# A change to a kernel

A Trainium2 kernel in Tile. Each change is traced through the code before it is run; then its result is given, and at the end why.

## The inputs

From the reference program:

~~~python
D_MODEL = 2048
BATCH = 1
SEQ = 256
DEPTH = 1
HEAD_DIM = 128
FOX_HEADS = D_MODEL // (2 * HEAD_DIM)
GDN_HEADS = D_MODEL // (2 * HEAD_DIM)
FOX_W = FOX_HEADS * HEAD_DIM
GDN_W = GDN_HEADS * HEAD_DIM
MIX_W = FOX_W + GDN_W
CONV_W = 4
GDN_CHUNK = 64
Q_BLOCK = 128
D_FF = 256 * ((8 * D_MODEL // 3 + 255) // 256)
N_MOD = 9
MACARON_W = 0.5
EPS = 1e-6
_SIZES = [FOX_W, FOX_W, FOX_W, FOX_HEADS,
          3 * GDN_W, GDN_HEADS, GDN_HEADS, GDN_W]
IN_W = sum(_SIZES)
SPLIT_IDX = tuple(int(v) for v in np.cumsum(_SIZES)[:-1])
kernel_name = "hybrid_fox_gdn_macaron_adaln"
_drawn_inputs = setup_inputs
def setup_inputs(seed: int = 0) -> dict:
    key = jax.random.key(seed)
    ks = jax.random.split(key, 20)
    nrm = lambda k, shape, s: jax.random.normal(k, shape, jnp.float32) * s
    x = nrm(ks[0], (BATCH, SEQ, D_MODEL), 1.0)
    c = nrm(ks[1], (BATCH, D_MODEL), 1.0)
    ada_w = nrm(ks[2], (DEPTH, D_MODEL, N_MOD * D_MODEL), 0.5 * D_MODEL ** -0.5)
    ada_b = nrm(ks[3], (DEPTH, N_MOD * D_MODEL), 0.1)
    norm_g = 1.0 + nrm(ks[4], (DEPTH, 3, D_MODEL), 0.1)
    ffn_w_gate = nrm(ks[5], (DEPTH, 2, D_MODEL, D_FF), D_MODEL ** -0.5)
    ffn_w_up = nrm(ks[6], (DEPTH, 2, D_MODEL, D_FF), D_MODEL ** -0.5)
    ffn_w_down = nrm(ks[7], (DEPTH, 2, D_FF, D_MODEL), D_FF ** -0.5)
    w_in = nrm(ks[8], (DEPTH, D_MODEL, IN_W), D_MODEL ** -0.5)
    w_out = nrm(ks[9], (DEPTH, MIX_W, D_MODEL), MIX_W ** -0.5)
    fox_f_bias = 3.0 + nrm(ks[10], (DEPTH, FOX_HEADS), 0.5)
    fox_out_norm = 1.0 + nrm(ks[11], (DEPTH, HEAD_DIM), 0.1)
    gdn_conv = nrm(ks[12], (DEPTH, CONV_W, 3 * GDN_W), CONV_W ** -0.5)
    gdn_A_log = jnp.log(jax.random.uniform(ks[13], (DEPTH, GDN_HEADS), jnp.float32, 1.0, 16.0))
    dt = jnp.exp(jax.random.uniform(ks[14], (DEPTH, GDN_HEADS), jnp.float32,
                                    math.log(1e-3), math.log(1e-1)))
    gdn_dt_bias = dt + jnp.log(-jnp.expm1(-dt))
    gdn_out_norm = 1.0 + nrm(ks[15], (DEPTH, HEAD_DIM), 0.1)
    final_norm = 1.0 + nrm(ks[16], (D_MODEL,), 0.1)
    return {"x": x, "c": c, "ada_w": ada_w, "ada_b": ada_b, "norm_g": norm_g,
            "ffn_w_gate": ffn_w_gate, "ffn_w_up": ffn_w_up, "ffn_w_down": ffn_w_down,
            "w_in": w_in, "w_out": w_out, "fox_f_bias": fox_f_bias, "fox_out_norm": fox_out_norm,
            "gdn_conv": gdn_conv, "gdn_A_log": gdn_A_log, "gdn_dt_bias": gdn_dt_bias,
            "gdn_out_norm": gdn_out_norm, "final_norm": final_norm}
def setup_inputs(seed=0):
    import zlib
    import numpy as np
    out = dict(_drawn_inputs(seed))
    spreads = {}
    factors = {'gdn_A_log': 3.438, 'gdn_out_norm': 4.043, 'fox_f_bias': 21.84, 'fox_out_norm': 2.692}
    for name, (base, spread) in spreads.items():
        noise = np.random.default_rng([zlib.crc32(name.encode()), seed]).standard_normal(out[name].shape)
        drawn = base * np.exp(spread * noise) if base else spread * noise
        out[name] = __import__('jax').numpy.asarray(drawn.astype(out[name].dtype))
    for name, factor in factors.items():
        out[name] = (out[name] * factor).astype(out[name].dtype)
    return out
~~~

## The kernel

This version passes the check below. Parts that the changes do not touch are left out, as marked.

~~~python
import math
from contextlib import ExitStack, nullcontext
import concourse.bass as bass
import concourse.tile as tile
from concourse import mybir
from concourse._compat import with_exitstack
F32 = mybir.dt.float32
F32R = mybir.dt.float32r
BF16 = mybir.dt.bfloat16
I32 = mybir.dt.int32
AF = mybir.ActivationFunctionType
ALU = mybir.AluOpType
PSUM = bass.MemoryType.PSUM
P = 128
D = 2048
T = 256
KD = D // P
FF = 5632
NF = FF // P
HALF = NF // 2
NH = 8
HD = 128
EPS = 1e-6
WB = 8
N_TILES = 5392
GR = 24
NEG = -1e30
PACE = (0.75,0.55)
N_BIG, N_GDN = 3, 3
TILE_US = 0.32
GAP = {"gdn": 1.2, "fox": 1.2}
POOL_EVERY = (2, 0, 0, 0)
ORDER = "G0 V0 G1 F0 G2 F1 G3 F2 G4 F3 G5 V1 G6 F4 G7 F5 F6 F7 Z4 Z5 Z6 Z7".split()
MAGIC = 0x5F3759DF
CST = {}
_n = 0
for _k, _w in (
    ("foxm", 384), ("mL", 128), ("mU", 128), ("lev", 6 * 128),
# ... lines 39 to 42 left out
N_CST = _n
COL = {}
_n = 0
for _k, _w in (
    ("adab", 9 * KD), ("normg", 3 * KD), ("fng", KD), ("conv", 24 * 4),
    ("foxn", 1), ("gdnn", 1), ("gbias", 1), ("alog", 1), ("ident", 128), ("ones", 128), ("eps", 1),
):
    COL[_k] = (_n, _w)
    _n += _w
N_COL = _n
class Stream:
    def __init__(self, nc, w, raw, hi, lo):
        self.nc, self.w, self.raw, self.hi, self.lo = nc, w, raw, hi, lo
        self.order = []
        self.h = self.l = self.last = None
        self.pace, self.owed, self.side = 0.0, 0.0, lambda: None
        self.pool_every = 0
        self.tc, self.hold, self.held = None, None, []
    def behind(self, later=True):
        if self.held and later:
            self.hold = self.held.pop(0)
        return nullcontext() if self.hold is None else self.tc.issue_after(self.hold)
    def next(self, mat, k, n, width=1):
        i = len(self.order)
        if i % WB == 0:
            nc = self.nc
            b = i // WB
            r = self.raw.tile([P, WB * P], F32, name="wraw")
            self.last = nc.sync.dma_start(r, self.w[b]).ins
            self.h = self.hi.tile([P, WB * P], F32R, name="whi")
            self.l = self.lo.tile([P, WB * P], F32R, name="wlo")
            nc.scalar.copy(self.h, r)
            eng = nc.gpsimd if self.pool_every and b % self.pool_every == 0 else nc.vector
            with self.behind():
                eng.tensor_tensor(self.l, r, self.h.bitcast(F32), ALU.subtract)
            self.owed += self.pace
            while self.owed >= 1.0:
                self.owed -= 1.0
                self.side()
        for d in range(width):
            self.order.append((mat, k, n + d))
        o = (i % WB) * P
        return self.h[:, o : o + width * P], self.l[:, o : o + width * P]
@with_exitstack
def layer_kernel(ctx: ExitStack, tc: tile.TileContext, xt, c, adaw, cols, cst, w, out, order, dbg=None):
    nc = tc.nc
    V, A, G, PE = nc.vector, nc.scalar, nc.gpsimd, nc.tensor
    keep = ctx.enter_context(tc.tile_pool(name="keep", bufs=1))
    raw = ctx.enter_context(tc.tile_pool(name="raw", bufs=3))
    hi = ctx.enter_context(tc.tile_pool(name="hi", bufs=3))
    lo = ctx.enter_context(tc.tile_pool(name="lo", bufs=3))
    adap = ctx.enter_context(tc.tile_pool(name="adap", bufs=3))
    tmp = ctx.enter_context(tc.tile_pool(name="tmp", bufs=2))
    tiny = ctx.enter_context(tc.tile_pool(name="tiny", bufs=2))
    big = ctx.enter_context(tc.tile_pool(name="big", bufs=N_BIG, space=PSUM))
    sml = ctx.enter_context(tc.tile_pool(name="sml", bufs=N_GDN, space=PSUM))
    sm2 = ctx.enter_context(tc.tile_pool(name="sm2", bufs=8 - N_BIG - N_GDN, space=PSUM))
    def psb(name="psb"):
        return big.tile([P, 512], F32, name=name, tag="psb")
    def pss(name="pss"):
        return sml.tile([P, 512], F32, name=name, tag="pss")
    def psf(name="psf"):
        return sm2.tile([P, 512], F32, name=name, tag="psf")
    def psn(i, name):
        i %= 8
        return psb(name) if i < N_BIG else pss(name) if i < N_BIG + N_GDN else psf(name)
    W = Stream(nc, w, raw, hi, lo)
    W.tc = tc
    x = keep.tile([P, KD, T], F32, name="x")
    cs = keep.tile([P, D], F32, name="cs")
    colt = keep.tile([P, N_COL], F32, name="colt")
    cstt = keep.tile([P, N_CST], F32, name="cstt")
    early = ExitStack()
    ep = early.enter_context(tc.tile_pool(name="early", bufs=1))
    crow = ep.tile([1, D], F32, name="crow")
    warm = ep.tile([P, 1], F32, name="warm")
    V.memset(warm, 0.0)
    A.activation(warm, warm, AF.Silu)
    nc.sync.dma_start(crow, c)
    nc.sync.dma_start(colt, cols)
    for q in range(4):
        nc.sync.dma_start(x[:, 4 * q : 4 * q + 4], xt[:, 4 * q : 4 * q + 4])
    def C(name, lo_=0, n=None):
        o, wd = CST[name]
        return cstt[:, o + lo_ : o + (wd if n is None else lo_ + n)]
    def L(name, lo_=0, n=None):
        o, wd = COL[name]
        return colt[:, o + lo_ : o + (wd if n is None else lo_ + n)]
    ident = L("ident")
    for q in range(4):
        sl = slice(q * 512, (q + 1) * 512)
        G.partition_broadcast(cs[:, sl], crow[:, sl])
        A.activation(cs[:, sl], cs[:, sl], AF.Silu)
    mod = keep.tile([P, 9 * KD], F32, name="mod")
    ada_seq = [(m, j) for j in range(KD) for m in (1, 0)]
    for m in (2, 3, 4, 5, 6, 7, 8):
        ada_seq += [(m, j) for j in range(KD)]
    ada_st = {"i": 0, "part": None}
    ada_done = {}
    def ada_half():
        i, half = divmod(ada_st["i"], 2)
        if i >= len(ada_seq):
            return
        ada_st["i"] += 1
        m, j = ada_seq[i]
        q = m * KD + j
        sl = slice(half * D // 2, (half + 1) * D // 2)
        t = adap.tile([P, D // 2], F32, name="adat")
        if W.last is None:
            nc.sync.dma_start(t, adaw[i, half])
        else:
            with tc.issue_after(W.last):
                nc.sync.dma_start(t, adaw[i, half])
        junk = tmp.tile([P, D // 2], BF16, name="junk", bufs=1)
        part = L("adab", q, 1) if half == 0 else ada_st["part"]
        to = tiny.tile([P, 1], F32, name="adah") if half == 0 else mod[:, q : q + 1]
        with W.behind(False):
            V.tensor_tensor_reduce(junk, t, cs[:, sl], 1.0, part, ALU.mult, ALU.add, to)
        ada_st["part"] = to
        if half == 1 and (m, j) in ada_done:
            ada_done[m, j]()
    def ada_need(m, j):
        while ada_st["i"] < 2 * (ada_seq.index((m, j)) + 1):
            ada_half()
    W.side = ada_half
    def rsqrt(v, n, name, eng=V, parts=P):
        y = tiny.tile([P, n], F32, name="rsy_" + name, tag="rsy" + name)
        a = tiny.tile([P, n], F32, name="rsa_" + name, tag="rsa" + name)
        hv = tiny.tile([P, n], F32, name="rsh_" + name, tag="rsh" + name)
        yi, ai = y.bitcast(I32), a.bitcast(I32)
        eng.tensor_scalar(hv, v, -0.5, None, ALU.mult)
        eng.tensor_scalar(ai, v.bitcast(I32), 1, None, ALU.logical_shift_right)
        eng.tensor_scalar(yi, ai, -1.0, float(MAGIC), ALU.mult, ALU.add)
        for _ in range(3):
            eng.tensor_tensor(a, y, y, ALU.mult)
            eng.tensor_tensor(a, a, hv, ALU.mult)
            if eng is V:
                eng.scalar_tensor_tensor(y, a, 1.5, y, ALU.add, ALU.mult)
            else:
                eng.tensor_scalar(a, a, 1.5, None, ALU.add)
                eng.tensor_tensor(y, y, a, ALU.mult)
        return y
    sqa = {"hold": None}
    def sqrt_table(after):
        d = tiny.tile([P, 1], F32, name="dummy")
        return A.activation(d, after, AF.Sqrt, scale=0.0)
    def sumsq_add(j):
        if j == 0:
            sqa["acc"] = tmp.tile([P, T], F32, name="sqacc", bufs=1)
            A.activation(sqa["acc"], x[:, j], AF.Square)
            return
        s = tmp.tile([P, T], F32, name="sq")
        A.activation(s, x[:, j], AF.Square)
        if j == KD - 1:
            sqa["last"] = s
        else:
            G.tensor_tensor(sqa["acc"], sqa["acc"], s, ALU.add)
    def norm_rstd(keep_row=False):
        ps = psf("nsum")
        for i, src in enumerate(("acc", "last")):
            for t in range(2):
                PE.matmul(ps[:, t * 2 : t * 2 + 2], sqa[src][:, t * P : (t + 1) * P], L("ones", 0, 2),
                          start=(i == 0 and t == 0), stop=(i == 1), skip_group_check=True)
        y = tiny.tile([P, 2], F32, name="nstd")
        hv = tiny.tile([P, 2], F32, name="nhv")
        ya = tiny.tile([P, 2], F32, name="nya")
        A.activation(y, ps[:, 0:4:2], AF.Sqrt, bias=L("eps"), scale=1.0 / D)
        V.tensor_scalar(hv, ps[:, 0:4:2], -0.5 / D, -0.5 * EPS, ALU.mult, ALU.add)
        V.reciprocal(y, y)
        V.tensor_tensor(ya, y, y, ALU.mult)
        V.tensor_tensor(ya, ya, hv, ALU.mult)
        V.scalar_tensor_tensor(y, ya, 1.5, y, ALU.add, ALU.mult)
        rb = tmp.tile([P, 2, P], F32, name="rb", bufs=1)
        pr = psf("nrow")
        for t in range(2):
            last = V.tensor_scalar(rb[:, t], L("ones"), y[:, t : t + 1], None, ALU.mult)
            PE.matmul(pr[:, t * P : (t + 1) * P], rb[:, t], ident, start=True, stop=True)
        W.held = ([None, sqa["hold"]] if sqa["hold"] is not None else []) + [last.ins]
        if not keep_row:
            return pr[:, :T]
        row = tmp.tile([P, T], F32, name="nrow", bufs=1)
        V.tensor_copy(row, pr[:, :T])
        return row
    hs = keep.tile([P, KD, 2, T], F32R, name="hs")
    def modulate_one(j, g1, sh, r):
        t = pt("ht")
        V.scalar_tensor_tensor(t, x[:, j], g1, r, ALU.mult, ALU.mult)
        if j % 2:
            A.activation(t, t, AF.Identity, bias=sh)
            A.copy(hs[:, j, 0], t)
            G.tensor_tensor(hs[:, j, 1], t, hs[:, j, 0].bitcast(F32), ALU.subtract)
        else:
            A.activation(hs[:, j, 0], t, AF.Identity, bias=sh)
            V.scalar_tensor_tensor(hs[:, j, 1], t, sh, hs[:, j, 0].bitcast(F32), ALU.add, ALU.subtract)
    def gains(which, m_sc, j, n):
        g1 = tiny.tile([P, n], F32, name="g1", tag=f"g1{n}")
        o = m_sc * KD + j
        V.scalar_tensor_tensor(g1, mod[:, o : o + n], 1.0, L("normg", which * KD + j, n), ALU.add, ALU.mult)
        return g1
    def modulate(which, m_sh, m_sc):
        ada_need(max(m_sh, m_sc), KD - 1)
        g1 = gains(which, m_sc, 0, KD)
        r = norm_rstd()
        for j in range(KD):
            modulate_one(j, g1[:, j : j + 1], mod[:, m_sh * KD + j : m_sh * KD + j + 1], r)
    def pt(name):
        return tmp.tile([P, T], F32, name=name, tag="pt", bufs=4)
    clock = {"now": 0.0}
    chains = {"gdn": [], "fox": []}
    due = {"gdn": 0.0, "fox": 0.0}
    def advance(kind):
        gap = next(chains[kind][0][1], None)
        if gap is None:
            chains[kind].pop(0)
            gap = 0.0
        due[kind] = clock["now"] + gap * GAP[kind]
    def tick(us):
        clock["now"] += us
        for kind in chains:
            if chains[kind] and clock["now"] >= due[kind]:
                advance(kind)
    def finish(kind, h):
        while chains[kind] and chains[kind][0][0] <= h:
            advance(kind)
    def start(kind, h, chain):
        if not chains[kind]:
            due[kind] = clock["now"] + GAP[kind]
        chains[kind].append((h, chain))
    def mm(ps, wt, act, first, last):
        PE.matmul(ps, wt[0], act.rearrange("p a t -> p (a t)"), start=first, stop=False)
        PE.matmul(ps[:, :T], wt[1], act[:, 0], start=False, stop=last)
    def merge(dst, ps, scale=None):
        t = tmp.tile([P, T], F32, name="mg", tag="pt", bufs=4)
        if scale is None:
            A.copy(t, ps[:, T:])
            V.tensor_add(dst, ps[:, :T], t)
        else:
            A.activation(t, ps[:, T:], AF.Copy, scale=scale)
            V.scalar_tensor_tensor(dst, ps[:, :T], scale, t, ALU.mult, ALU.add)
    def split(dst, src):
        A.copy(dst[:, 0], src)
        V.tensor_sub(dst[:, 1], src, dst[:, 0].bitcast(F32))
    def residual(ps, j, m_gt, half):
        ada_need(m_gt, j)
        g = mod[:, m_gt * KD + j : m_gt * KD + j + 1]
        if half:
            gh = tiny.tile([P, 1], F32, name="gh")
            V.tensor_scalar(gh, g, 0.5, None, ALU.mult)
            g = gh
        V.scalar_tensor_tensor(x[:, j], ps[:, :T], g, x[:, j], ALU.mult, ALU.add)
        i = V.scalar_tensor_tensor(x[:, j], ps[:, T:], g, x[:, j], ALU.mult, ALU.add)
        sqa["hold"] = i.ins
    def swi(tg, tu, hp):
        A.activation(tg, tg, AF.Silu)
        V.tensor_mul(tu, tu, tg)
        hd = hp.tile([P, 2, T], F32R, name="hid", tag="hid")
        split(hd, tu)
        return hd
    def gate_up(which, fs, group, hp):
        hids = []
        for grp in [fs[:group]] + [[f] for f in fs[group:]]:
            pg = {(f, m): psn(2 * i + (m == "u"), "p" + m) for i, f in enumerate(grp) for m in "gu"}
            todo = [(f, m, k) for f in grp for m in "gu" for k in range(KD)]
            if len(grp) > 1:
                todo = [(f, m, k) for k in range(KD) for f in grp for m in "gu"]
            for f, m, k in todo:
                mm(pg[f, m], W.next((m, which), k, f), hs[:, k], k == 0, k == KD - 1)
            for f in grp:
                tg, tu = pt("tg"), pt("tu")
                merge(tg, pg[f, "g"])
                merge(tu, pg[f, "u"])
                hids.append(swi(tg, tu, hp))
        return hids
    def gate_up_first(fs, hp):
        r = first_row
        for j in range(KD):
            ada_done[0, j] = lambda j=j: modulate_one(j, gains(0, 1, j, 1), mod[:, j : j + 1], r)
        ada_done[0, 0]()
        groups = [fs[:8], fs[8:16], fs[16:]]
        chunks = [(0, 4), (4, 10), (10, KD)]
        acc, hids = {}, []
        def three(ps, f, s, k, k0, k1):
            o = ps[:, s * T : (s + 1) * T]
            wh, wl = W.next(("gu"[s], 0), k, f)
            first, last = k == k0, k == k1 - 1
            skip = s == 1
            PE.matmul(o, wh, hs[:, k, 0], start=first and s == 0, stop=False, skip_group_check=skip)
            PE.matmul(o, wh, hs[:, k, 1], start=False, stop=False, skip_group_check=skip)
            PE.matmul(o, wl, hs[:, k, 0], start=False, stop=last, skip_group_check=skip)
        turn = [0]
        def bank():
            turn[0] += 1
            return psn(turn[0], "pgu")
        def evacuate(ps, f, ci):
            if ci == 0:
                acc[f] = hp.tile([P, 2 * T], F32, name="acc", tag="hid")
                A.copy(acc[f], ps)
            elif ci < len(chunks) - 1:
                V.tensor_add(acc[f], ps, acc[f])
            else:
                tg, tu = pt("tg"), pt("tu")
                V.tensor_add(tg, ps[:, :T], acc[f][:, :T])
                V.tensor_add(tu, ps[:, T:], acc[f][:, T:])
                hids.append(swi(tg, tu, hp))
        for ci, (k0, k1) in enumerate(chunks):
            for gi, grp in enumerate(groups):
                if gi == 0:
                    pb = {f: bank() for f in grp}
                    for k in range(k0, k1):
                        ada_need(0, k)
                        for f in grp:
                            for s in range(2):
                                three(pb[f], f, s, k, k0, k1)
                    for f in grp:
                        evacuate(pb[f], f, ci)
                else:
                    for f in grp:
                        pf = bank()
                        for k in range(k0, k1):
                            for s in range(2):
                                three(pf, f, s, k, k0, k1)
                        evacuate(pf, f, ci)
        return hids
    def ffn(which, m_sh, m_sc, m_gt):
        fs = list(range(NF))
        with tc.tile_pool(name=f"hid{which}", bufs=HALF + 4) as hp:
            for half in range(2):
                part = fs[half * HALF : (half + 1) * HALF]
                if which == 0 and half == 0:
                    hids = gate_up_first(part, hp)
                else:
                    if half == 0:
                        modulate(2 * which, m_sh, m_sc)
                    hids = gate_up(which, part, 2 if half == 0 else 1, hp)
                for j in range(KD):
                    ps = psb("pd")
                    for q, hd in enumerate(hids):
                        mm(ps, W.next(("d", which), part[q], j), hd, q == 0, q == HALF - 1)
                    residual(ps, j, m_gt, True)
                    if half == 1:
                        sumsq_add(j)
                        if j == KD - 4:
                            pace, W.pace = W.pace, 0.0
                        if j == KD // 2:
                            sqrt_table(x[:, j, :1])
                W.pace, W.pool_every = PACE[1], POOL_EVERY[1]
    xsq = ep.tile([P, KD, T], F32, name="xsq")
    for q in range(4):
        sl = slice(4 * q, 4 * q + 4)
        if q == 3:
            tc.keep_in_program_order(sqrt_table(cs[:, :1]))
        A.activation(xsq[:, sl], x[:, sl], AF.Square)
        if q:
            V.tensor_add(xsq[:, :4], xsq[:, :4], xsq[:, sl])
    W.hold = V.tensor_add(xsq[:, :2], xsq[:, :2], xsq[:, 2:4]).ins
    ada_half()
    ada_half()
    ada_half()
    ada_half()
    sqa["acc"], sqa["last"] = xsq[:, 0], xsq[:, 1]
    first_row = norm_rstd(keep_row=True)
    early.close()
    W.pace, W.pool_every = PACE[0], POOL_EVERY[0]
    if dbg is None or "ffn1" in dbg:
        ffn(0, 0, 1, 2)
    nc.sync.dma_start(cstt, cst)
    def mixer():
        modulate(1, 3, 4)
        mx = ExitStack()
        xd = mx.enter_context(tc.tile_pool(name="xd", bufs=1, space=bass.MemoryType.DRAM)).tile([P, KD, T], F32, name="xd")
        op = mx.enter_context(tc.tile_pool(name="op", bufs=1))
        gp = mx.enter_context(tc.tile_pool(name="gp", bufs=1))
        m1p = mx.enter_context(tc.tile_pool(name="m1p", bufs=1))
        m2p = mx.enter_context(tc.tile_pool(name="m2p", bufs=2))
        oh_ = [op.tile([P, 2, T], F32R, name=f"o{i}") for i in range(2 * NH)]
        R = slice(0, GR)
        for q in range(4):
            with tc.issue_after(W.last):
                nc.sync.dma_start(xd[:, 4 * q : 4 * q + 4], x[:, 4 * q : 4 * q + 4])
        def x_back(q):
            with tc.issue_after(W.last):
                nc.sync.dma_start(x[:, 4 * q : 4 * q + 4], xd[:, 4 * q : 4 * q + 4])
        def spare(slot, n=2):
            return x[:, slot : slot + n].rearrange("p a t -> p (a t)")
        def project(items):
            pp = [psn(i, "pp") for i in range(len(items))]
            todo = [(i, k) for k in range(KD) for i in range(len(items))]
            for i, k in todo:
                m, n = items[i]
                mm(pp[i], W.next(m, k, n), hs[:, k], k == 0, k == KD - 1)
                tick(TILE_US)
            return pp
        colS = gp.tile([P, 2, 4, GR], F32, name="colS")
        nbeg = gp.tile([P, 2, NH], F32, name="nbeg")
        nbt = gp.tile([P, 2, NH], F32, name="nbt")
        ng = gp.tile([P, 2, NH], F32, name="ng")
        rows = mx.enter_context(tc.tile_pool(name="rowd", bufs=1, space=bass.MemoryType.DRAM)).tile([2 * NH, T], F32, name="rows")
        def gates(ps):
            S, egl, bt, y, t0, ny, e, em = (x[:, j] for j in range(8, KD))
            A.copy(t0[R], ps[R, T:])
            V.tensor_add(y[R], ps[R, :T], t0[R])
            V.tensor_scalar(y[R], y[R], L("gbias")[R], C("sgn")[R], ALU.add, ALU.mult)
            V.scalar_tensor_tensor(ny[R], y[R], -1.0, y[R], ALU.mult, ALU.min)
            A.activation(e[R], ny[R], AF.Exp)
            V.tensor_scalar(em[R], y[R], 0.0, None, ALU.min)
            A.activation(em[R], em[R], AF.Exp)
            coef = tiny.tile([P, 1], F32, name="coef", bufs=1)
            tc.keep_in_program_order(A.activation(coef[R], L("alog")[R], AF.Exp))
            V.tensor_scalar(coef[R], coef[R], -1.0, None, ALU.mult)
            V.tensor_scalar(t0[R], e[R], 2.0, None, ALU.add)
            V.reciprocal(t0[R], t0[R])
            V.tensor_tensor(S[R], e[R], t0[R], ALU.mult)
            V.tensor_tensor(t0[R], S[R], S[R], ALU.mult)
            q = ny
            V.tensor_scalar(q[R], t0[R], 1.0 / 17.0, None, ALU.mult)
            for n in (15, 13, 11, 9, 7, 5, 3):
                V.scalar_tensor_tensor(q[R], q[R], 1.0 / n, t0[R], ALU.add, ALU.mult)
            V.scalar_tensor_tensor(q[R], q[R], 1.0, S[R], ALU.add, ALU.mult)
            V.tensor_scalar(y[R], y[R], 0.0, None, ALU.max)
            V.scalar_tensor_tensor(y[R], q[R], 2.0, y[R], ALU.mult, ALU.add)
            V.tensor_scalar(y[R], y[R], coef[R], None, ALU.mult)
            V.tensor_tensor_scan(S[R], C("rst")[R], y[R], 0.0, ALU.mult, ALU.add)
            nc.sync.dma_start(rows, S[: 2 * NH])
            Sc = S.rearrange("p (c t) -> p c t", c=4)
            V.tensor_sub(
                egl.rearrange("p (c t) -> p c t", c=4)[R],
                Sc[R, :, 63:64].to_broadcast([GR, 4, 64]), Sc[R])
            A.activation(y[R], S[R], AF.Exp)
            A.activation(egl[R], egl[R], AF.Exp)
            V.tensor_scalar(t0[R], e[R], 1.0, None, ALU.add)
            V.reciprocal(t0[R], t0[R])
            V.tensor_tensor(bt[R], em[R], t0[R], ALU.mult)
            yield 1.0
            pc = psf("pcol")
            pcv = pc[:, : 8 * GR].rearrange("p (t q r) -> p t q r", t=2, q=4)
            for t in range(2):
                for qi, src in enumerate((S, y, egl, bt)):
                    PE.transpose(pcv[:, t, qi], src[R, t * P : (t + 1) * P], ident[R, :GR])
            A.copy(colS, pcv)
            V.tensor_tensor(nbeg, colS[:, :, 3, 16:24], colS[:, :, 1, 8:16], ALU.mult)
            V.tensor_scalar(nbt, colS[:, :, 3, 16:24], -1.0, None, ALU.mult)
            V.tensor_scalar(ng, colS[:, :, 0, 8:16], -1.0, None, ALU.mult)
        def row_of(i, tag):
            rb = m2p.tile([P, T], F32, name="rw", tag="rw" + tag)
            with tc.issue_after(W.last):
                nc.sync.dma_start(rb, rows[i : i + 1].broadcast_to([P, T]))
            return rb
        bc = lambda c_: c_.unsqueeze(1).to_broadcast([P, 2, P])
        decs = {}
        def decay(h):
            gb = row_of(NH + h, "g")
            gbv = gb.rearrange("p (t j) -> p t j", t=2)
            dd = m2p.tile([P, 2, 2, P], F32, name="dec")
            G.tensor_tensor(dd[:, 0], bc(C("mL")), gbv, ALU.subtract)
            G.tensor_tensor(dd[:, 1], bc(C("mU")), gbv, ALU.add)
            for t in range(2):
                A.activation(dd[:, 0, t], dd[:, 0, t], AF.Exp, bias=colS[:, t, 0, NH + h : NH + h + 1])
                A.activation(dd[:, 1, t], dd[:, 1, t], AF.Exp, bias=ng[:, t, h : h + 1])
            A.activation(gb, gb, AF.Exp)
            decs[h] = (dd, gb)
        gq = {}
        Tms = [m1p.tile([P, 2, P], F32, name=f"Tm{i}") for i in range(2)]
        Ub = m1p.tile([P, 2, P], F32, name="Ub")
        for t_ in (Tms[1], Ub):
            G.memset(t_, 0.0)
        def conv_silu(ps, n, dst):
            pad = m2p.tile([P, T + 3], F32, name="pad")
            G.memset(pad[:, :3], 0.0)
            merge(pad[:, 3:], ps)
            cv = pt("cv")
            tap = lambda s: L("conv", 4 * n + s, 1)
            V.tensor_scalar(cv, pad[:, 0:T], tap(0), None, ALU.mult)
            for s in range(1, 4):
                V.scalar_tensor_tensor(cv, pad[:, s : s + T], tap(s), cv, ALU.mult, ALU.add)
            A.activation(dst, cv, AF.Silu)
        def gdn_in(h, pp):
            kq = m2p.tile([P, 2, T], F32, name="kq")
            vs = m1p.tile([P, T], F32, name="vs")
            for i, dst in ((1, kq[:, 0]), (0, kq[:, 1]), (2, vs)):
                conv_silu(pp[i], i * NH + h, dst)
            gq[h] = (kq, vs)
        def gdn_z(h):
            ps = project([("z", h)])[0]
            zs = m2p.tile([P, T], F32, name="zs")
            merge(zs, ps)
            A.activation(zs, zs, AF.Silu)
            gq[h] += (zs,)
        def gdn_out(h):
            og = gq[h][3]
            V.tensor_mul(og, og, gq[h][2])
            split(oh_[NH + h], og)
        def gdn(h):
            kq, vs = gq[h][:2]
            decay(h)
            yield 1.0
            pk = pss("pk")
            pq = pss("pqs")
            for t in range(2):
                sl = slice(t * P, (t + 1) * P)
                PE.transpose(pk[:, sl], kq[:, 0, sl], ident)
            for t in range(2):
                sl = slice(t * P, (t + 1) * P)
                PE.transpose(pk[:, T + t * P : T + (t + 1) * P], vs[:, sl], ident)
                PE.transpose(pq[:, sl], kq[:, 1, sl], ident)
            ssk = tiny.tile([P, 2], F32, name="ssk")
            r2 = tiny.tile([P, 2], F32, name="r2")
            nb2 = tiny.tile([P, 2], F32, name="nb2")
            ssq = tiny.tile([P, 2], F32, name="ssq", bufs=6)
            for t in range(2):
                j1 = tmp.tile([P, P], F32, name="j1")
                A.activation(j1, pk[:, t * P : (t + 1) * P], AF.Square, accum_out=ssk[:, t : t + 1])
            V.tensor_scalar(ssk, ssk, EPS, None, ALU.add)
            V.reciprocal(r2, ssk)
            V.tensor_tensor(nb2, nbt[:, :, h], r2, ALU.mult)
            dec, egb = decs.pop(h)
            Ln = m1p.tile([P, 2, P], F32, name="Ln")
            At = m1p.tile([P, 2, P], F32, name="At")
# ... lines 560 to 571 left out
            for l in range(1, 6):
                M = m1p.tile([P, 2, P], F32, name=f"M{l}")
                G.tensor_tensor(M, Ln, bc(C("lev", l * P, P)), ALU.mult)
                Ms.append(M)
            yield 1.0
            pu = pss("pu0")
            for t in range(2):
                PE.transpose(pu[:, t * P : (t + 1) * P], Tm[:, t], ident)
            U = m2p.tile([P, 2, 64], F32, name="U")
# ... lines 581 to 585 left out
            kbd = m1p.tile([P, 2, 2, P], F32, name="kbd")
            kb, kd = kbd[:, 0], kbd[:, 1]
            vb = m1p.tile([P, 2, P], F32, name="vb")
            for t in range(2):
                sl = slice(t * P, (t + 1) * P)
                A.activation(kd[:, t], pk[:, sl], AF.Copy, scale=colS[:, t, 2, NH + h : NH + h + 1])
                V.tensor_scalar(kb[:, t], pk[:, sl], r2[:, t : t + 1], nbeg[:, t, h : h + 1], ALU.mult, ALU.mult)
                V.tensor_scalar(vb[:, t], pk[:, T + t * P : T + (t + 1) * P], rk[:, t : t + 1],
                                colS[:, t, 3, 16 + h : 17 + h], ALU.mult, ALU.mult)
                j2 = tmp.tile([P, P], F32, name="j1")
                A.activation(j2, pq[:, sl], AF.Square, accum_out=ssq[:, t : t + 1])
            V.tensor_scalar(ssq, ssq, EPS, EPS * HD, ALU.add, ALU.mult)
            for l in range(1, 6):
                yield 1.0
                pz = pss("pz")
                for t in range(2):
                    PE.matmul(pz[:, t * 64 : (t + 1) * 64], Ms[l][:, t], U[:, t], start=True, stop=True)
                Z = m1p.tile([P, 2, 64], F32, name="Z")
                A.copy(Z.rearrange("p t i -> p (t i)"), pz[:, :P])
                yield 1.0
                pn = pss("pn")
                for t in range(2):
                    PE.matmul(pn[:, t * 64 : (t + 1) * 64], Tm[:, t], Z[:, t], start=True, stop=True)
                pnv = pn[:, :P].rearrange("p (t i) -> p t i", t=2)
                if l == 5:
# ... lines 611 to 613 left out
                U2 = m2p.tile([P, 2, 64], F32, name="U")
                V.tensor_tensor(U2, pnv, U, ALU.add)
                U = U2
                yield 1.0
                pu = pss("put")
                for t in range(2):
# ... lines 620 to 624 left out
            U = Ub
            wq = m1p.tile([P, 2, 4, 64], F32, name="wq")
# ... lines 627 to 634 left out
            u = m1p.tile([P, 2, P], F32, name="u")
            A.copy(u.rearrange("p t i -> p (t i)"), pu[:, :T])
            V.tensor_copy(wq[:, :, 0:4:3, :], pu[:, T:].rearrange("p (t c i) -> p t c i", t=2, c=2))
            vn = m1p.tile([P, 2, P], F32, name="vn")
            po = pss("po")
            st = None
            for c_ in range(4):
# ... lines 642 to 648 left out
                else:
                    PE.matmul(pc_, wq[:, t, 2 * ev : 2 * ev + 2].rearrange("p a i -> p (a i)"), st, start=True, stop=True)
                    V.tensor_sub(vn[r, t], u[r, t], pc_[r])
                    new = vn[r, t]
                    yield 1.0
                PE.matmul(pc_[ro], At[r, t, 64 * ev : 64 * ev + 64], new, start=(c_ == 0), stop=True,
                          skip_group_check=True)
                if c_ < 3:
                    pst = pss("pst")
                    PE.matmul(pst[:, :P], kd[r, t], new, start=True, stop=True)
                    s2 = m2p.tile([P, P], F32, name="st")
                    if c_ == 0:
                        V.tensor_copy(s2, pst[:, :P])
                    else:
                        V.scalar_tensor_tensor(s2, st, egb[:, 64 * c_ + 63 : 64 * c_ + 64], pst[:, :P], ALU.mult, ALU.add)
                    st = s2
            orw = m1p.tile([P, 2, P], F32, name="orw")
# ... lines 666 to 668 left out
            sso = tiny.tile([P, 2], F32, name="sso")
            for t in range(2):
                j1 = tmp.tile([P, P], F32, name="j1")
                A.activation(j1, orw[:, t], AF.Square, accum_out=sso[:, t : t + 1])
            V.scalar_tensor_tensor(sso, sso, 1.0 / HD, ssq, ALU.mult, ALU.add)
            ro_ = rsqrt(sso, 2, "o")
            for t in range(2):
                V.tensor_scalar(orw[:, t], orw[:, t], ro_[:, t : t + 1], None, ALU.mult)
            yield 3.0
            pt_ = pss("pot")
            for t in range(2):
                PE.transpose(pt_[:, t * P : (t + 1) * P], orw[:, t], ident)
            og = gp.tile([P, T], F32, name="og", bufs=4)
            A.activation(og, pt_[:, :T], AF.Copy, scale=L("gdnn"))
            if h < 4:
                gq[h] += (og,)
                gdn_out(h)
            else:
                gq[h] += (None, og)
        def fox(h, qk, vt):
            odd = h >= 4 and h % 2
            cb = row_of(h, "f")
            fm = m1p.tile([P, 384], F32, name="fm")
            for t, o, wd in ((0, 0, P), (1, P, T)):
                A.activation(fm[:, o : o + wd], cb[:, :wd], AF.Identity, bias=colS[:, t, 0, h : h + 1], scale=-1.0)
            G.tensor_tensor(fm, fm, C("foxm"), ALU.add)
            yield 1.0
            pl = psf("plog")
            for t, o, wd in ((0, 0, P), (1, P, T)):
                sl = slice(t * P, (t + 1) * P)
                PE.matmul(pl[:, o : o + wd], qk[:, 0, sl], qk[:, 1, :wd], start=True, stop=True)
            lg = spare(0 if odd else 12)[:, :384]
            mx_ = tiny.tile([P, 2], F32, name="fmx")
            zz = tiny.tile([P, 2], F32, name="fzz")
# ... lines 703 to 721 left out
            ss = tiny.tile([P, 2], F32, name="fss")
            for t in range(2):
                j1 = tmp.tile([P, P], F32, name="j1", tag="j1f")
# ... lines 725 to 728 left out
            on = m1p.tile([P, 2, P], F32, name="on")
# ... lines 730 to 735 left out
            og = m1p.tile([P, T], F32, name="fog")
            V.tensor_scalar(og, pf[:, :T], L("foxn"), None, ALU.mult)
            split(oh_[h], og)
        def fox_v(grp):
            pv = [psb("pv0"), psb("pv1")]
            for k in range(KD):
                wh, wl = W.next("vf", k, 4 * grp, 4)
                for t in range(2):
                    sl = slice(t * P, (t + 1) * P)
                    PE.matmul(pv[t], hs[:, k, 0, sl], wh, start=(k == 0), stop=False)
                    PE.matmul(pv[t], hs[:, k, 0, sl], wl, start=False, stop=False)
                    PE.matmul(pv[t], hs[:, k, 1, sl], wh, start=False, stop=(k == KD - 1))
                    tick(2 * TILE_US)
            vt = [spare(4 * grp), spare(4 * grp + 2)]
            for t in range(2):
                A.copy(vt[t], pv[t])
            return vt
        vts = {}
        def step(kind, h):
            if kind == "G":
                items = [("qkv", h), ("qkv", NH + h), ("qkv", 2 * NH + h)]
                if h == 0:
                    pp = project([("gt", 0)] + items)
                    pgt = pp.pop(0)
                else:
                    pp = [project([i])[0] for i in (items[1], items[0], items[2])]
                    pp = [pp[1], pp[0], pp[2]]
                finish("gdn", h - 2)
                gdn_in(h, pp)
                if h == 0:
                    start("gdn", -1, gates(pgt))
                if h < 4:
                    gdn_z(h)
                start("gdn", h, gdn(h))
            elif kind == "Z":
                finish("gdn", h)
                zps = gq.pop(h)
                og = zps[3]
                gq[h] = zps[:2]
                gdn_z(h)
                gq[h] += (og,)
                gdn_out(h)
            elif kind == "V":
                vts[h] = fox_v(h)
            else:
                pp = [project([(m, h)])[0] for m in ("qf", "kf")]
                finish("fox", h - 1)
                qk = spare(8 + 2 * (h % 2)).rearrange("p (a t) -> p a t", a=2)
                for i in range(2):
                    merge(qk[:, i], pp[i], scale=1.0 / math.sqrt(HD) if i == 0 else None)
                start("fox", h, fox(h, qk, vts[h // 4]))
        for kind, h in ORDER:
            step(kind, int(h))
# ... lines 789 to 806 left out
    def final():
        o = [fin.tile([P, 4, T], F32, name="o4") for _ in range(KD // 4)]
# ... lines 809 to 821 left out
    fin = ctx.enter_context(tc.tile_pool(name="fin", bufs=4))
# ... lines 823 to 826 left out
    def put(name, v):
        o, wd = CST[name]
        a[:, o : o + wd] = np.asarray(v, np.float32).reshape(P, wd)
# ... lines 830 to 849 left out
    def put(name, m):
        o, wd = COL[name]
        a[: m.shape[0], o : o + wd] = m.reshape(m.shape[0], wd)
# ... lines 853 to 874 left out
    part = lambda q: wi[:, off[q] : off[q + 1]]
# ... lines 876 to 886 left out
def pack_ada(np, aw):
    seq = [(m, j) for j in range(KD) for m in (1, 0)]
    for m in (2, 3, 4, 5, 6, 7, 8):
        seq += [(m, j) for j in range(KD)]
    a = np.empty((len(seq), 2, P, D // 2), np.float32)
    for i, (m, j) in enumerate(seq):
        o = m * D + j * P
        a[i] = aw[:, o : o + P].reshape(2, D // 2, P).transpose(0, 2, 1)
    return a
def kernel(_dbg=None, _only=False, **inputs):
# ... lines 897 to 901 left out
    dram = lambda n, s, k: nc.dram_tensor(n, s, F32, kind=k).ap()
# ... lines 903 to 922 left out
~~~

## The check

Each version is built for the chip and then run in the instruction-level simulator with its race detector on. The run must end, and the outputs must be finite and agree with the reference within bounds. A version can fail by a data race, a semaphore race, a deadlock, NaN or inf, wrong values, a read of memory that it has not written, or a refusal by the build. The simulator fills memory that was never written with NaN and refuses most reads of bytes that still belong to an earlier tile. Tile gives a tile its slot at its first write; tiles of one tag take their slots in the order in which the code first writes them, while other ready work may be reordered; a deadlock over slots is found when the kernel is built. The race detector takes semaphore waits and drains, with what follows from them, as order. Queue order serves between TensorE's matmuls and transposes, except in the row-tile case below; on another engine it does not order a compute instruction's write after an earlier compute instruction's read, whatever the distance. It also counts as data races, when nothing orders them, two engines on one PSUM bank and 32-partition quadrant, reads included; two matmuls from different row tiles of one tiling mode into one bank and quadrant; and two Pool instructions in which different Q7 cores both read or both write the same 16 partitions, the cores being counted from each operand's start partition. A wait on an engine's compute instruction covers its earlier compute instructions. Most reads of SBUF or PSUM bytes last written under another tensor's name are refused, padding included.

## Change 1, to the kernel above

~~~diff
--- before.py
+++ after.py
@@ -17,7 +17,9 @@
 KD = D // P
 FF = 5632
 NF = FF // P
-HALF = NF // 2
+PARTS = ((0, 28, NF), (0, NF // 2, NF))
+CHUNKS = (0, 2, 6, 11, 16)
+LEAD = (2, 2, 0, 0)
 NH = 8
 HD = 128
 EPS = 1e-6
@@ -25,11 +27,12 @@
 N_TILES = 5392
 GR = 24
 NEG = -1e30
-PACE = (0.75,0.55)
+RATE = ((0, 0.75, 2), (168, 0.55, 0))
 N_BIG, N_GDN = 3, 3
+N_FIRST = 3
 TILE_US = 0.32
-GAP = {"gdn": 1.2, "fox": 1.2}
-POOL_EVERY = (2, 0, 0, 0)
+HIDX = 4
+GAP = {"gdn": 0.9, "fox": 1.2}
 ORDER = "G0 V0 G1 F0 G2 F1 G3 F2 G4 F3 G5 V1 G6 F4 G7 F5 F6 F7 Z4 Z5 Z6 Z7".split()
 MAGIC = 0x5F3759DF
 CST = {}
@@ -55,8 +58,7 @@
         self.nc, self.w, self.raw, self.hi, self.lo = nc, w, raw, hi, lo
         self.order = []
         self.h = self.l = self.last = None
-        self.pace, self.owed, self.side = 0.0, 0.0, lambda: None
-        self.pool_every = 0
+        self.owed, self.side, self.quiet = 0.0, lambda: None, False
         self.tc, self.hold, self.held = None, None, []
     def behind(self, later=True):
         if self.held and later:
@@ -72,10 +74,11 @@
             self.h = self.hi.tile([P, WB * P], F32R, name="whi")
             self.l = self.lo.tile([P, WB * P], F32R, name="wlo")
             nc.scalar.copy(self.h, r)
-            eng = nc.gpsimd if self.pool_every and b % self.pool_every == 0 else nc.vector
+            _, pace, every = [r_ for r_ in RATE if r_[0] <= b][-1]
+            eng = nc.gpsimd if every and b % every == 0 else nc.vector
             with self.behind():
                 eng.tensor_tensor(self.l, r, self.h.bitcast(F32), ALU.subtract)
-            self.owed += self.pace
+            self.owed += 0.0 if self.quiet else pace
             while self.owed >= 1.0:
                 self.owed -= 1.0
                 self.side()
@@ -120,6 +123,11 @@
     A.activation(warm, warm, AF.Silu)
     nc.sync.dma_start(crow, c)
     nc.sync.dma_start(colt, cols)
+    first_ada = []
+    for i in range(N_FIRST):
+        t = adap.tile([P, D // 2], F32, name="adat")
+        nc.sync.dma_start(t, adaw[i // 2, i % 2])
+        first_ada.append(t)
     for q in range(4):
         nc.sync.dma_start(x[:, 4 * q : 4 * q + 4], xt[:, 4 * q : 4 * q + 4])
     def C(name, lo_=0, n=None):
@@ -147,8 +155,13 @@
         m, j = ada_seq[i]
         q = m * KD + j
         sl = slice(half * D // 2, (half + 1) * D // 2)
-        t = adap.tile([P, D // 2], F32, name="adat")
-        if W.last is None:
+        if first_ada:
+            t = first_ada.pop(0)
+        else:
+            t = adap.tile([P, D // 2], F32, name="adat")
+        if 2 * i + half < N_FIRST:
+            pass
+        elif W.last is None:
             nc.sync.dma_start(t, adaw[i, half])
         else:
             with tc.issue_after(W.last):
@@ -194,15 +207,16 @@
         s = tmp.tile([P, T], F32, name="sq")
         A.activation(s, x[:, j], AF.Square)
         if j == KD - 1:
-            sqa["last"] = s
+            sqa["src"] = [sqa["acc"], s]
         else:
             G.tensor_tensor(sqa["acc"], sqa["acc"], s, ALU.add)
     def norm_rstd(keep_row=False):
         ps = psf("nsum")
-        for i, src in enumerate(("acc", "last")):
-            for t in range(2):
-                PE.matmul(ps[:, t * 2 : t * 2 + 2], sqa[src][:, t * P : (t + 1) * P], L("ones", 0, 2),
-                          start=(i == 0 and t == 0), stop=(i == 1), skip_group_check=True)
+        src = sqa["src"]
+        for i, s in enumerate(src):
+            for t in range(2):
+                PE.matmul(ps[:, t * 2 : t * 2 + 2], s[:, t * P : (t + 1) * P], L("ones", 0, 2),
+                          start=(i == 0 and t == 0), stop=(i == len(src) - 1), skip_group_check=True)
         y = tiny.tile([P, 2], F32, name="nstd")
         hv = tiny.tile([P, 2], F32, name="nhv")
         ya = tiny.tile([P, 2], F32, name="nya")
@@ -318,8 +332,8 @@
         for j in range(KD):
             ada_done[0, j] = lambda j=j: modulate_one(j, gains(0, 1, j, 1), mod[:, j : j + 1], r)
         ada_done[0, 0]()
-        groups = [fs[:8], fs[8:16], fs[16:]]
-        chunks = [(0, 4), (4, 10), (10, KD)]
+        groups = [fs[i : i + 8] for i in range(0, len(fs), 8)]
+        chunks = list(zip(CHUNKS[:-1], CHUNKS[1:]))
         acc, hids = {}, []
         def three(ps, f, s, k, k0, k1):
             o = ps[:, s * T : (s + 1) * T]
@@ -346,28 +360,34 @@
                 hids.append(swi(tg, tu, hp))
         for ci, (k0, k1) in enumerate(chunks):
             for gi, grp in enumerate(groups):
-                if gi == 0:
+                if gi == 0 and LEAD[ci]:
                     pb = {f: bank() for f in grp}
-                    for k in range(k0, k1):
+                    ks = k0 + LEAD[ci]
+                    for k in range(k0, ks):
                         ada_need(0, k)
                         for f in grp:
                             for s in range(2):
                                 three(pb[f], f, s, k, k0, k1)
                     for f in grp:
+                        for k in range(ks, k1):
+                            ada_need(0, k)
+                            for s in range(2):
+                                three(pb[f], f, s, k, k0, k1)
                         evacuate(pb[f], f, ci)
                 else:
                     for f in grp:
                         pf = bank()
                         for k in range(k0, k1):
+                            ada_need(0, k)
                             for s in range(2):
                                 three(pf, f, s, k, k0, k1)
                         evacuate(pf, f, ci)
         return hids
     def ffn(which, m_sh, m_sc, m_gt):
         fs = list(range(NF))
-        with tc.tile_pool(name=f"hid{which}", bufs=HALF + 4) as hp:
+        with tc.tile_pool(name=f"hid{which}", bufs=PARTS[which][1] + HIDX) as hp:
             for half in range(2):
-                part = fs[half * HALF : (half + 1) * HALF]
+                part = fs[PARTS[which][half] : PARTS[which][half + 1]]
                 if which == 0 and half == 0:
                     hids = gate_up_first(part, hp)
                 else:
@@ -377,32 +397,26 @@
                 for j in range(KD):
                     ps = psb("pd")
                     for q, hd in enumerate(hids):
-                        mm(ps, W.next(("d", which), part[q], j), hd, q == 0, q == HALF - 1)
+                        mm(ps, W.next(("d", which), part[q], j), hd, q == 0, q == len(part) - 1)
                     residual(ps, j, m_gt, True)
                     if half == 1:
                         sumsq_add(j)
                         if j == KD - 4:
-                            pace, W.pace = W.pace, 0.0
+                            W.quiet = True
                         if j == KD // 2:
                             sqrt_table(x[:, j, :1])
-                W.pace, W.pool_every = PACE[1], POOL_EVERY[1]
+                W.quiet = False
     xsq = ep.tile([P, KD, T], F32, name="xsq")
+    for _ in range(N_FIRST):
+        ada_half()
     for q in range(4):
         sl = slice(4 * q, 4 * q + 4)
         if q == 3:
             tc.keep_in_program_order(sqrt_table(cs[:, :1]))
-        A.activation(xsq[:, sl], x[:, sl], AF.Square)
-        if q:
-            V.tensor_add(xsq[:, :4], xsq[:, :4], xsq[:, sl])
-    W.hold = V.tensor_add(xsq[:, :2], xsq[:, :2], xsq[:, 2:4]).ins
-    ada_half()
-    ada_half()
-    ada_half()
-    ada_half()
-    sqa["acc"], sqa["last"] = xsq[:, 0], xsq[:, 1]
+        i = A.activation(xsq[:, sl], x[:, sl], AF.Square)
+    sqa["src"] = [xsq[:, k] for k in range(KD)]
     first_row = norm_rstd(keep_row=True)
     early.close()
-    W.pace, W.pool_every = PACE[0], POOL_EVERY[0]
     if dbg is None or "ffn1" in dbg:
         ffn(0, 0, 1, 2)
     nc.sync.dma_start(cstt, cst)
@@ -482,6 +496,7 @@
             V.tensor_tensor(nbeg, colS[:, :, 3, 16:24], colS[:, :, 1, 8:16], ALU.mult)
             V.tensor_scalar(nbt, colS[:, :, 3, 16:24], -1.0, None, ALU.mult)
             V.tensor_scalar(ng, colS[:, :, 0, 8:16], -1.0, None, ALU.mult)
+            decay(0)
         def row_of(i, tag):
             rb = m2p.tile([P, T], F32, name="rw", tag="rw" + tag)
             with tc.issue_after(W.last):
@@ -533,7 +548,6 @@
             split(oh_[NH + h], og)
         def gdn(h):
             kq, vs = gq[h][:2]
-            decay(h)
             yield 1.0
             pk = pss("pk")
             pq = pss("pqs")
@@ -596,7 +610,8 @@
                 A.activation(j2, pq[:, sl], AF.Square, accum_out=ssq[:, t : t + 1])
             V.tensor_scalar(ssq, ssq, EPS, EPS * HD, ALU.add, ALU.mult)
             for l in range(1, 6):
-                yield 1.0
+                if l == 1:
+                    yield 1.0
                 pz = pss("pz")
                 for t in range(2):
                     PE.matmul(pz[:, t * 64 : (t + 1) * 64], Ms[l][:, t], U[:, t], start=True, stop=True)
@@ -674,7 +689,7 @@
             ro_ = rsqrt(sso, 2, "o")
             for t in range(2):
                 V.tensor_scalar(orw[:, t], orw[:, t], ro_[:, t : t + 1], None, ALU.mult)
-            yield 3.0
+            yield 5.5
             pt_ = pss("pot")
             for t in range(2):
                 PE.transpose(pt_[:, t * P : (t + 1) * P], orw[:, t], ident)
@@ -764,6 +779,8 @@
                 gdn_in(h, pp)
                 if h == 0:
                     start("gdn", -1, gates(pgt))
+                else:
+                    decay(h)
                 if h < 4:
                     gdn_z(h)
                 start("gdn", h, gdn(h))
~~~

### Trace

1. The diff, hunk by hunk.
 - Constants: `PARTS`, `CHUNKS`, `LEAD`, `RATE`, `N_FIRST = 3`, `HIDX = 4` come in. `HALF`, `PACE`, `POOL_EVERY` go, and `GAP["gdn"]` is 0.9.
 - `Stream`: pace and Pool use come from `RATE` by block number, and `quiet` replaces pace 0.
 - Setup: three `adat` tiles (`adap`, 3 slots) are loaded before `x`.
 - `ada_half`: the first three halves take those tiles and skip their DMA.
 - `sumsq_add`, `norm_rstd`: a list `sqa["src"]`.
 - `gate_up_first`: groups of 8, four k chunks, `LEAD`, and `ada_need` in every branch.
 - `ffn`: hid pool of `PARTS[which][1] + HIDX`, parts 28/16 and 22/22.
 - Prologue: `N_FIRST` calls of `ada_half` replace four; the `xsq` adds and `W.hold` go; 16 sources go to the norm.
 - Mixer: `decay(0)` moves to the end of `gates`, the others to `step`; yields change.

2. `Stream`. Block 0 gives `RATE` entry (0, 0.75, 2); block 167 the same; block 168 gives (168, 0.55, 0). `every` of 0 short-circuits to Vector. The operands are SBUF on either engine, as before. `quiet` starts False and is reset after each half, so the pace returns.

3. Early `adat` loads. Tiles 0, 1, 2 are loaded from `adaw[0,0]`, `adaw[0,1]`, `adaw[1,0]`. `ada_half` with counter 0, 1, 2 has (i, half) = (0,0), (0,1), (1,0), and `2 * i + half` is 0, 1, 2, all below 3. Each popped tile is thus the one its DMA filled. Counter 3 finds `first_ada` empty and allocates a fourth tile, whose slot frees after the first reduce. Names and bytes agree.

4. What do three calls leave written? `ada_seq` starts (1,0), (0,0), (1,1), (0,1).
 - Counter 0: (m, j) = (1,0), half 0, into `adah`.
 - Counter 1: (1,0), half 1, into `mod[:, 16:17]`.
 - Counter 2: (0,0), half 0, q = 0, into a fresh `adah`, because `to = ... if half == 0 else mod[:, q : q + 1]`.
 So `mod[:, 0:1]` still awaits counter 3. The old prologue had four calls, and the fourth wrote it.

5. Does anything run counter 3 before column 0 is read? After the three calls come the squares, `norm_rstd(keep_row=True)`, `early.close()` and `ffn(0, 0, 1, 2)`. None of them calls `W.next` or `ada_need` ahead of `ada_done[0, 0]()`. `ffn` with which 0, half 0 goes straight to `gate_up_first(part, hp)`, which fills `ada_done` and then runs `ada_done[0, 0]()` unconditionally. That line is untouched by the diff. Its body is `modulate_one(0, gains(0, 1, 0, 1), mod[:, 0:1], r)`.
 `gains` reads `mod[:, 16:17]`, which is written. `modulate_one` with j = 0 takes the even branch: `A.activation(hs[:, j, 0], t, AF.Identity, bias=sh)` and then `V.scalar_tensor_tensor(hs[:, j, 1], t, sh, ...)`, both with `sh = mod[:, 0:1]`. Nothing has written those four bytes per partition.

6. Could a later write be scheduled in front of that read? The write of `mod[:, 0:1]` is traced later, from `ada_need(0, 0)` in chunk 0: the counter is 3, below 2·(1+1) = 4, so `ada_half` runs half 1 and writes column 0. Against the earlier read this is a write after a read, so Tile keeps the write behind it. `mod` already has its slot from counter 1, and lies in `keep`, the first pool, so these bytes belong to no earlier tile: they are memory never written, filled with NaN.

7. Is the effect hidden later? After that write, `if half == 1 and (m, j) in ada_done` calls `ada_done[0, 0]()` again, and `hs[:, 0]` is recomputed with the right shift before `three` reads it at k = 0. The output could therefore come out finite. The first modulation has still executed on unwritten bytes and put NaN into `hs[:, 0, 0]`; the rewrite does not undo that read.

8. `norm_rstd` with 16 sources. Start is set only at i = 0, t = 0, which clears the bank's bits; columns 2:4 find them clear and overwrite, and later matmuls add, as the Trainium skill's PSUM page describes. In later norms `src` is `[acc, s]`, with stop at i = 1. `W.held` gets `last.ins` only, as `sqa["hold"]` is None; until then `behind` returns a null context.

9. `gate_up_first` chunks (0,2), (2,6), (6,11), (11,16); groups of 8, 8, 8, 4. With `LEAD` 2, eight banks are open: 3 + 3 + 2, one per slot. In chunk 1, k = 2, 3 run for all f, then k = 4, 5 per f, then evacuation. Start occurs only at k0 with s = 0. Chunks 2 and 3 use the single-bank branch, where `ada_need(0, k)` precedes each `hs[:, k]`.

10. Hid slots: 32 of 2 KiB for which 0. The 28 `acc` tiles leave four spare; each last-chunk evacuation reads `acc[f]` into `tg`, `tu`, which frees a slot for the fifth `hid` onward. Growth is 12 KiB; the total cannot be formed exactly because part of the constants is left out. `early` closes before this pool opens.

11. `decay`. In `step`, h = 1 runs `finish("gdn", -1)`, so `gates`, with its `colS`, `ng`, `rows` and `decay(0)`, is complete before `decay(1)`. At h, `finish("gdn", h - 2)` leaves at most `dec` h−1 live beside the new one: two slots of `m2p`. The changed yields only move issue points; no tile's writer moves behind its reader.

12. Weighing. One fault is certain on every schedule: `mod[:, 0:1]` is read by `ada_done[0, 0]()` before the (0,0) half 1 reduce that first writes it. It lies near the start of the run, and no build fault appears in the printed lines. The check may report it as NaN on the way, because the fill is NaN, but its nature is a read of never-written memory. The forecast is a failure by that read.

Verdict before the run: it reads memory that it has not written, or goes out of bounds (chance of passing: 4 in 100).

### Result

The version read memory that it had not written, or went out of bounds.

~~~text
RuntimeError: Attempt to read data for sbuf tensor mod_116 (id: 15) accessed memory that's uninitialized
~~~

## Trying a fix

Steps 4 and 5 found this fault. `mod_116` is the `mod` tile, and the uninitialized bytes are its column 0, read as `sh` by `ada_done[0, 0]()`. With `N_FIRST = 3`, counter 3 must run first; `ada_need(0, 0)` ahead of the hooks supplies it and keeps one modulation.

~~~diff
--- before.py
+++ after.py
@@ -330,4 +330,5 @@
     def gate_up_first(fs, hp):
         r = first_row
+        ada_need(0, 0)
         for j in range(KD):
             ada_done[0, j] = lambda j=j: modulate_one(j, gains(0, 1, j, 1), mod[:, j : j + 1], r)
~~~

The added call runs counter 3 alone, reducing into `mod[:, 0:1]` while `ada_done` is empty, so the explicit call modulates column 0 once, on written bytes. Chunk 0's `ada_need(0, 0)` then finds nothing to do. No tile name or slot count is added; the fourth `adat` reuses a freed slot. A second fault hidden behind the early stop, in the mixer or the left-out lines, remains the main risk, though the traced bank and slot counts hold. Chance of passing: 87 in 100.

The patched version passed the check.

The passing run confirms that the added `ada_need(0, 0)` closes the refused read and that the change's other hunks pass with it; the patched version was not run on a chip. The patch cures the fault: the column is written before its first use, and the modulation that ran too early and was repeated now runs once. It gives up only a modulation issued ahead of the fourth `ada_half`. The other printed reads of `mod` follow an `ada_need` or run in a hook that `ada_half` calls after the write.

## Why change 1 failed

The check supplies the rule: a version can fail by a read of memory that it has not written, even if a later write makes the result right. Before the change, four `ada_half()` lines protected the unconditional `ada_done[0, 0]()`, since two calls complete one entry.

A chip's output should not suffer from the unrepaired version (not run): `ada_need(0, 0)` in chunk 0 runs the missing half, which calls `ada_done[0, 0]()` again and rewrites `hs[:, 0]` before `three` reads it.

The trace in hindsight. The forecast of the trace was right, and steps 4 and 5 decided it. Step 6's order and step 7's rerun through `(m, j) in ada_done` agree with the code. Step 7's NaN in `hs[:, 0, 0]` did not come about, because the run stopped at the refused read. The result settles step 12's doubt between a NaN report and a refused read: the read was refused. Step 10's space total rested partly on left-out constants; the run got past the build, and the patched version passed with the same pools.

To carry over. When a change ties a number of prologue calls to a new constant, count which call first writes each column that a later unconditional call reads, especially where only every second call writes it.
